# A change to a kernel

A Trainium2 kernel in raw Bass. Each change is traced through the code before it is run; then its result is given, and at the end why.

## The inputs

From the reference program:

~~~python
D_MODEL = 2048
BATCH = 1
SEQ = 256
DEPTH = 2
DEC_BATCH = 8
DEC_SEQ = 4
PAST_LEN = 1024
PAGE_SIZE = 128
N_EVEN = (DEPTH + 1) // 2
N_ODD = DEPTH // 2
W_A = D_MODEL // 2
H_A = 8
DH_A = W_A // H_A
MOBA_BLOCK = 256
MOBA_TOPK = 3
Q_CHUNK = 16
W_B = D_MODEL // 2
POOL_WINDOWS = (2, 4, 8, 16)
N_POOL = len(POOL_WINDOWS)
GW_B = W_B // N_POOL
POOL_HIST = max(POOL_WINDOWS) - 1
W_C = D_MODEL
H_C = 8
DH_C = W_C // H_C
MLSTM_CHUNK = 64
F_BIAS = 3.0
EPS = 1e-6
kernel_name = 'moba_pool_mlstm_hybrid_step'
_drawn_inputs = setup_inputs
def setup_inputs(seed: int = 0) -> dict:
    key = jax.random.key(seed)
    ks = jax.random.split(key, 24)
    f32 = jnp.float32
    n_pages = PAST_LEN // PAGE_SIZE
    n_used = DEC_BATCH * n_pages
    n_phys = n_used + max(1, n_used // 4)
    page_table = jax.random.permutation(ks[0], n_phys)[:n_used].reshape(DEC_BATCH, n_pages).astype(jnp.int32)
    nrm = lambda k, shp, s=1.0: jax.random.normal(k, shp, f32) * s
    return {
        'x_prompt': nrm(ks[1], (BATCH, SEQ, D_MODEL)),
        'x_sample': nrm(ks[2], (DEC_BATCH, DEC_SEQ, D_MODEL)),
        'cache_k': nrm(ks[3], (N_EVEN, n_phys, PAGE_SIZE, H_A, DH_A)),
        'cache_v': nrm(ks[4], (N_EVEN, n_phys, PAGE_SIZE, H_A, DH_A)),
        'state_pool': nrm(ks[5], (N_EVEN, DEC_BATCH, POOL_HIST, W_B)),
        'state_C': nrm(ks[6], (N_ODD, DEC_BATCH, H_C, DH_C, DH_C), DH_C ** -0.5),
        'state_n': nrm(ks[7], (N_ODD, DEC_BATCH, H_C, DH_C), 0.5),
        'state_m': nrm(ks[8], (N_ODD, DEC_BATCH, H_C), 0.5),
        'page_table': page_table,
        'c_prompt': nrm(ks[9], (BATCH, D_MODEL)),
        'c_sample': nrm(ks[10], (DEC_BATCH, D_MODEL)),
        'ada_w': nrm(ks[11], (DEPTH, D_MODEL, 3 * D_MODEL), 0.5 * D_MODEL ** -0.5),
        'ada_b': nrm(ks[12], (DEPTH, 3 * D_MODEL), 0.01),
        'norm_pre': 1.0 + nrm(ks[13], (DEPTH, D_MODEL), 0.05),
        'norm_post': 1.0 + nrm(ks[14], (DEPTH, D_MODEL), 0.05),
        'w_in_even': nrm(ks[15], (N_EVEN, D_MODEL, 4 * W_A + 2 * W_B), D_MODEL ** -0.5),
        'pool_w': nrm(ks[16], (N_EVEN, N_POOL, GW_B, GW_B), GW_B ** -0.5),
        'pool_scale': 1.0 + nrm(ks[17], (N_EVEN, W_B), 0.1),
        'w_out_even': nrm(ks[18], (N_EVEN, W_A + W_B, D_MODEL), (W_A + W_B) ** -0.5),
        'w_in_odd': nrm(ks[19], (N_ODD, D_MODEL, 5 * W_C + 2 * H_C), D_MODEL ** -0.5),
        'b_igate': nrm(ks[20], (N_ODD, H_C), 0.1),
        'b_fgate': F_BIAS + nrm(ks[21], (N_ODD, H_C), 0.5),
        'head_norm': 1.0 + nrm(ks[22], (N_ODD, W_C), 0.05),
        'w_out_odd': nrm(ks[23], (N_ODD, W_C, D_MODEL), W_C ** -0.5),
    }
def setup_inputs(seed=0):
    import zlib
    import numpy as np
    out = dict(_drawn_inputs(seed))
    spreads = {}
    factors = {}
    for name, (base, spread) in spreads.items():
        noise = np.random.default_rng([zlib.crc32(name.encode()), seed]).standard_normal(out[name].shape)
        drawn = base * np.exp(spread * noise) if base else spread * noise
        out[name] = __import__('jax').numpy.asarray(drawn.astype(out[name].dtype))
    for name, factor in factors.items():
        out[name] = (out[name] * factor).astype(out[name].dtype)
    return out
~~~

## The kernel

This version passes the check below. Parts that the changes do not touch are left out, as marked.

~~~python
import math
from contextlib import ExitStack, contextmanager
import concourse.bass as bass
from concourse import mybir
F32 = mybir.dt.float32
F32R = mybir.dt.float32r
I32 = mybir.dt.int32
ALU = mybir.AluOpType
ACT = mybir.ActivationFunctionType
AX = mybir.AxisListType
P = 128
D = 2048
KC = D // P
TP, SB, ST = 256, 8, 4
TS = SB * ST
NT = TP + TS
NC = 1 + SB
H = 8
DH = 128
WA = H * DH
PAGES, PAGE = 8, 128
PAST = PAGES * PAGE
# ... lines 23 to 25 left out
HIST = 15
GW = 256
DC = 256
EPS = 1e-6
# ... lines 30 to 38 stand in the diff
CONST = {}
_at = 0
for _n, _w in (("ident", P), ("dist", 384), ("slope", H), ("cneg", 384), ("sbias", PAST), ("own", SB * TS), ("sneg", TS),
# ... lines 42 to 45 left out
def slab_plan():
    first, slot, uses, before = {}, [], [], []
    last, count = {}, {}
    for name, kind in PHASES:
        first[name] = len(slot)
        for s in SLOTS_FOR[kind] * TRIPS[kind]:
# ... lines 52 to 70 left out
def trunk_kernel(nc, A, OUT):
    first, slot, uses, before = slab_plan()
    ctx = ExitStack()
    with ctx:
        def sb(name, shape, dt=F32):
            return ctx.enter_context(nc.sbuf_tensor(name, shape, dt))
        def sem(name):
            return ctx.enter_context(nc.semaphore(name))
        wbuf = sb("wbuf", [P, 2, KC, GW])
# ... lines 80 to 83 left out
        xT = sb("xT", [P, KC, NT])
        yT = sb("yT", [P, KC, NT])
# ... lines 86 to 89 left out
        scT = sb("scT", [P, KC, NC])
        rstd = sb("rstd", [P, NT])
# ... lines 92 to 107 left out
            def take(self, rows, *dims):
                n = math.prod(dims)
                ap = arena[0:rows, self.at:self.at + n]
                self.at += n
                assert self.at <= arena_words, self.at
                if len(dims) == 2:
                    return ap.rearrange("p (a b) -> p a b", b=dims[1])
                if len(dims) == 3:
                    return ap.rearrange("p (a b c) -> p a b c", b=dims[1], c=dims[2])
                return ap
        bank = [ctx.enter_context(nc.psum_tensor(f"bank{i}", [P, 512], F32)) for i in range(4)]
        pair = [ctx.enter_context(nc.psum_tensor(f"pair{i}", [P, 1024], F32)) for i in range(2)]
        bank += [pair[0][:, 0:512], pair[0][:, 512:1024], pair[1][:, 0:512], pair[1][:, 512:1024]]
        proj = bank[0:2]
        w_loaded = [[sem(f"w_loaded{s}{half}") for half in "ab"] for s in range(2)]
        hi_ready = sem("hi_ready")
        lo_ready = sem("lo_ready")
# ... lines 125 to 127 left out
        proj_free = sem("proj_free")
        act_order, dve_order = sem("act_order"), sem("dve_order")
        phase_met = sem("phase_met")
        small_loaded = sem("small_loaded")
        ptab_loaded = sem("ptab_loaded")
        stored = sem("stored")
        block = ctx.enter_context(nc.Block())
        pe, act, dve, pool, sp = nc.tensor, nc.scalar, nc.vector, nc.gpsimd, nc.sync
        class Own:
# ... lines 137 to 156 left out
            def turns(self, start, end, **per):
                with self.eng.Fori(start, end) as i:
                    self.turn = ((i - start) if start else i, per)
                    for name, c in self.counts.items():
                        c.enter(*self.turn_of(name))
                    yield i
                    did = {n: c.k for n, c in self.counts.items() if c.k}
                    assert did == per, f"a turn raises {did}"
                    for c in self.counts.values():
                        c.leave(end - start)
                    self.turn = None
        AO, VO = Own(act, act_order), Own(dve, dve_order)
        def apart(eng):
            eng.wait_ge(small_loaded, 16 * N_SMALL)
        n_store = [0]
        def store(out, in_, slow=False):
            n_store[0] += 1
            act.dma_start(out, in_, allow_slow_non_contiguous=slow).then_inc(stored, 16)
        S = {}
# ... lines 176 to 182 stand in the diff
        signals("ga_exp", "gb_exp", "scores", "x_max", "p_exp", "p_ready", "pt_turned",
                "pt_read", "ktok_turned", "ktok_read", "vtok_turned", "vtok_read", "att_out", "att_read")
        signals("hist_turned", "hist_read", "u_turned", "u_read", "d_ready", "pool_out", "pool_read", "pool_loaded")
        signals("qk_kept", "silu_gb", "gate_done", "cp_stored", "kt_turned", "kt_read_act", "kt_read_dve", "s_scores", "s_read", "s_max", "s_exp", "s_ready", "s_turned", "s_pt", "s_out", "s_out_read", "qm_ready", "v_used", "s_rows", "s_rows_read")
        k_loaded = [sem(f"k_loaded{s}") for s in range(KD)]
        v_loaded = [sem(f"v_loaded{s}") for s in range(VD)]
        signals("gate_sums", "g_ln", "gl_ready", "rows_ready", "cw_turned", "cw_read", "wg_loaded", "sn_loaded",
                "m0_loaded", "gx")
        signals("rm", "nm_bc", "kt_t", "kt_r", "vt_t", "vt_r", "st", "e_in", "e_exp", "w_ready", "bc2", "bc2_r",
# ... lines 192 to 194 left out
        c_stored = [sem(f"c_stored{s}") for s in range(8)]
        signals("y_turned", "y_read")
        def wview(w):
            return w.rearrange("(kc p) n -> p kc n", p=P)
        w_ada = [wview(A["ada_w"][l, :, :]) for l in range(2)]
        w_even = wview(A["w_in_even"][0, :, :])
        w_out = [wview(A["w_out_even"][0, :, :]), wview(A["w_out_odd"][0, :, :])]
        w_odd = wview(A["w_in_odd"][0, :, :])
        kpage = A["cache_k"][0].rearrange("g t h d -> t g (h d)")
        vpage = A["cache_v"][0].rearrange("g t h d -> t g (h d)")
        stateC = A["state_C"][0].rearrange("b h (v p) d -> p b h v d", p=P)
        outC = OUT["C_sample"][0].rearrange("b h (v p) d -> p b h v d", p=P)
        EVEN_COL = [j * WA for j in range(6)]
        ODD_COL = [0, D, 2 * D, 3 * D, 4 * D]
# ... lines 209 to 219 stand in the diff
        early_at = ar.at
        ar.at = mod_at
        sq = ar.take(P, KC, NT)
        ar = Arena()
# ... lines 224 to 226 left out
        vtok_s = ar.take(TS, WA)
        sample_at = ar.at
        gbs = ar.take(P, 8, NT)
        even_common = ar.at
        ktok_s = ar.take(TS, WA)
# ... lines 232 to 242 left out
        ar.at = even_common
        hist = ar.take(120, WA)
# ... lines 245 to 247 left out
        dT = ar.take(P, 2, NT)
        pw = ar.take(P, 8, GW)
# ... lines 250 to 256 stand in the diff
        XW = PAST + TS
        sx = [ar.take(TS, XW)]
        pT = ar.take(P, 9 * TS)
        so = ar.take(TS, WA)
        sstat = ar.take(TS, 16)
        ar = Arena()
        cring = ar.take(P, 8, 2 * DC)
# ... lines 264 to 294 left out
        ar.at = early_at
# ... lines 296 to 298 left out
        ar.at = mod_at
        gr.update({n: ar.take(H, NT) for n in ("ig", "lf", "t1", "b", "c", "M")})
        ar.at = e_at
# ... lines 302 to 305 left out
        split_before, split_first, n_split = [], {}, 0
# ... lines 307 to 315 left out
        def load_slab(n, src, turns=0):
            for half in range(2):
                b = before[n]
                if b is not None and kind_of[b] == "ada":
                    sp.wait_ge(proj_ready, turns * 4 + (2 * b + half + 1))
                elif b is not None:
                    sp.wait_ge(lo_ready, turns * (4 * len(SLOTS_FOR[kind_of[b]])) + (4 * split_before[b] + 2 * (half + 1)))
                sp.dma_start(wbuf[:, slot[n], 8 * half:8 * half + 8, :], src[:, 8 * half:8 * half + 8, :]).then_inc(w_loaded[slot[n]][half], 16)
        def load_first(name, source):
            for j in range(len(SLOTS_FOR[KINDS[name]])):
                load_slab(first[name] + j, source(0, j))
# ... lines 327 to 336 left out
        def load_odd():
            base, per = first["odd"], 5
            for j in range(per):
                load_slab(base + j, cols(w_odd, ODD_COL[j]))
                if j == 2:
                    sp.wait_ge(phase_met, 12)
                    for b in range(SB):
                        sp.dma_start(cring[:, b, :].rearrange("p (v d) -> p v d", v=2), stateC[:, b, 0, :, :]).then_inc(c_loaded[b], 16)
            with sp.Fori(1, H) as h:
                for j in range(per):
                    load_slab(base + per + j, cols(w_odd, h * GW + ODD_COL[j]), h - 1)
                    if j == 3:
                        for b in range(SB):
                            sp.wait_ge(c_stored[b], h * 16)
                            sp.dma_start(cring[:, b, :].rearrange("p (v d) -> p v d", v=2),
                                         stateC[:, b, bass.ds(h, 1), :, :].rearrange("p h v d -> p (h v) d")).then_inc(c_loaded[b], 16)
        @block.sync
        def _(eng):
# ... lines 355 to 362 stand in the diff
                    if not (first_turn and j < depth):
                        sp.wait_ge(freed, b * (PAGES * per_page) + (j + 1 - depth) * per_page)
                    page = sp.value_load(ptab[0:1, bass.ds(b * PAGES + j, 1)], min_val=0, max_val=79)
                    sp.dma_start(ring[:, j % depth, :], cache[:, bass.ds(page, 1), :].rearrange("t g x -> t (g x)"))\
# ... lines 367 to 377 stand in the diff
            load_phase("out1", lambda i, j: cols(w_out[1], i * (2 * GW) + j * GW))
        @block.gpsimd
        def _(eng):
            with pool.Fori(0, H) as h:
                for b in range(SB):
                    pool.wait_ge(S["c_new"], h * SB + (b + 1))
                    pool.dma_start(outC[:, b, bass.ds(h, 1), :, :].rearrange("p h v d -> p (h v) d"),
                                   cring[:, b, :].rearrange("p (v d) -> p v d", v=2)).then_inc(c_stored[b], 16)
            for b in range(SB):
                pool.wait_ge(c_stored[b], 16 * H)
        def slab_count(n0, i, per_phase, j):
            return i * per_phase + (n0 + j)
        def turn(out, in_, rows, width):
            return pe.transpose(out, in_, ident[0:rows, 0:rows])
        @block.tensor
        def _(eng):
            def product(phase, i, j):
                per, n = len(SLOTS_FOR[KINDS[phase]]), first[phase] + j
                for q in range(4):
                    pe.wait_ge(h_lo_ready, 4 * in_phase[phase] + q + 1)
                    pe.wait_ge(lo_ready, quarter(phase, i, j, q))
                    for mt in range(2):
                        if q == 0:
                            pe.wait_ge(proj_free, i * (2 * per) + (2 * n + mt + PF - 1))
# ... lines 402 to 411 left out
            def product_c(phase, i, j):
                n = first[phase] + j
                s = slot[n]
                for kc in range(KC):
                    if kc % 8 == 0:
                        pe.wait_ge(w_loaded[s][kc // 8], i * 16 + 16 * uses[n])
                    if kc == 0:
                        pe.wait_ge(proj_free, i * 4 + (2 * n + PF - 2))
                    last = pe.matmul(proj[j][0:NC, 0:GW], scT[:, kc, :], wbuf[:, s, kc, :], start=kc == 0, stop=kc == KC - 1)
                    if kc % 8 == 7:
                        last.then_inc(proj_ready, 1)
            def turn_mod(l):
                pe.wait_ge(proj_free, 2 * (first[f"ada{l}"] + 2 * TRIPS["ada"]) + PF)
                for c in range(48):
                    last = turn(bank[2][:, c * NC:(c + 1) * NC], mod_rows[l][:, c * P:(c + 1) * P], NC, P)
                last.then_inc(S["mod_turned"], 1)
            def wait_read(phase, i, j):
                pe.wait_ge(proj_free, i * (2 * len(SLOTS_FOR[KINDS[phase]])) + (2 * (first[phase] + j) + 2 + PF))
            def sum_squares(key, t):
                for q in range(4):
                    pe.wait_ge(S["x_squared"], 4 * norm[key] + q + 1)
                    for c in range(4 * q, 4 * q + 4):
                        last = pe.matmul(bank[4][:, 0:NT], ones[:, :], t[:, c, :], start=c == 0, stop=c == KC - 1)
                last.then_inc(S["x_summed"], 1)
            def meet(own_last, value):
                pe.wait_ge(own_last, value)
                pe.sem_inc(phase_met, 1)
# ... lines 439 to 444 stand in the diff
                b = bank[6 + c % 2]
# ... lines 446 to 459 stand in the diff
            meet(S["mod_turned"], 1)
            pe.wait_ge(phase_met, 3)
            with pe.Fori(0, TRIPS["even"]) as g:
                product("even", g, 0)
                product("even", g, 1)
                product("even", g, 2)
                wait_read("even", g, 1)
# ... lines 467 to 481 left out
                for hh in range(2):
                    pe.wait_ge(S["p_ready"], g * 2 + (hh + 1))
                    for k in range(3):
                        last = turn(bank[6 + hh][:, k * P:(k + 1) * P], xs[hh][:, k * P:(k + 1) * P], P, P)
                    last.then_inc(S["pt_turned"], 1)
                product("even", g, 5)
# ... lines 488 to 492 left out
                    last = pe.matmul(bank[2][:, hh * TP + P:(hh + 1) * TP], v[:, 1, :], pts[hh][:, TP:384], start=False, stop=True,
                                     skip_group_check=True)
# ... lines 495 to 509 stand in the diff
                    pe.wait_ge(S["hist_read"], 2)
                if g == 1:
# ... lines 512 to 520 left out
            pe.wait_ge(phase_met, 9)
            def turn_page(b, j):
                pe.wait_ge(k_loaded[j % KD], b * (16 * PAGES // KD) + 16 * (j // KD + 1))
                pe.wait_ge(S["kt_read_act"], b * PAGES + (j + 1))
                pe.wait_ge(S["kt_read_dve"], b * PAGES + (j + 1))
                for hh in range(2):
                    for h in range(4):
                        last = turn(bank[hh][:, h * P:(h + 1) * P], kring[:, j % KD, (4 * hh + h) * P:(4 * hh + h + 1) * P], P, P)
                    last.then_inc(S["kt_turned"], 1)
            def sample_scores(b):
# ... lines 531 to 533 left out
                for j in range(PAGES):
                    pe.wait_ge(S["kt_read_act"], b * PAGES + (j + 2))
                    pe.wait_ge(S["kt_read_dve"], b * PAGES + (j + 2))
# ... lines 537 to 544 left out
            def sample_values(b):
# ... lines 546 to 550 left out
                turn(bank[3][0:TS, PAGES * TS:(PAGES + 1) * TS], sx[0][:, PAST:XW], TS, TS).then_inc(S["s_turned"], 1)
                pe.wait_ge(S["s_pt"], b + 1)
                for j in range(PAGES):
                    pe.wait_ge(v_loaded[j % VD], b * (16 * PAGES // VD) + 16 * (j // VD + 1))
# ... lines 555 to 573 left out
            pe.wait_ge(phase_met, 12)
# ... lines 575 to 577 left out
            sum_squares("post0", sq)
            pe.wait_ge(proj_free, 2 * first["ada1"] + PF)
            with pe.Fori(0, TRIPS["ada"] // 2) as i:
                for j in range(2):
                    product_c("ada1", i, j)
            sum_squares("pre1", yT)
            with pe.Fori(TRIPS["ada"] // 2, TRIPS["ada"]) as i:
                for j in range(2):
                    product_c("ada1", i, j)
            turn_mod(1)
            pe.wait_ge(S["wg_loaded"], 16)
            pe.wait_ge(S["sn_loaded"], 16)
# ... lines 590 to 598 stand in the diff
            for k, r in enumerate((gr["c"], gr["w"])):
                for s in range(3):
                    n = P if s < 2 else TS
                    last = turn(bank[5][0:n, 24 * k + 8 * s:24 * k + 8 * s + 8], r[:, s * P:s * P + n], H, n)
            last.then_inc(S["cw_turned"], 1)
            pe.wait_ge(S["cw_read"], 1)
            with pe.Fori(0, H) as h:
                product("odd", h, 0)
# ... lines 607 to 612 left out
                wait_read("odd", h, 1)
# ... lines 614 to 626 left out
                wait_read("odd", h, 2)
# ... lines 628 to 712 left out
            for dc in range(2):
                turn(bank[4][0:64, dc * P:(dc + 1) * P], nnew[:, dc, :], P, 64)
                last = turn(bank[2][0:H, dc * P:(dc + 1) * P], nprm[:, dc, :], P, H)
            last.then_inc(S["n_turned"], 1)
            with pe.Fori(0, TRIPS["out"]) as i:
# ... lines 718 to 727 stand in the diff
                    last = turn(bank[5 + k % 2][0:rows_, c * P:(c + 1) * P], xT[:, 4 * f + c, tc * P:tc * P + rows_], P, rows_)
                last.then_inc(S["y_turned"], 1)
        @block.scalar
        def _(eng):
            A1 = AO.link
            def high(phase, i, j, quarters):
                n = first[phase] + j
                s = slot[n]
                for q in quarters:
                    act.wait_ge(w_loaded[s][q // 2], i * (16 * SLOTS_FOR[KINDS[phase]].count(s)) + 16 * uses[n])
                    act.wait_ge(unit_used, quarter(phase, i, j, q))
                    A1(act.activation(w_hi[:, q, :, :], wbuf[:, s, 4 * q:4 * q + 4, :], ACT.Copy), hi_ready)
# ... lines 740 to 749 left out
            def high_h(phase, ready=None):
                for q in range(4):
                    if ready:
                        ready(q)
                    A1(act.activation(h_hi[:, 4 * q:4 * q + 4, :], yT[:, 4 * q:4 * q + 4, :], ACT.Copy), h_hi_ready)
            def squares(key, src, dst):
                for q in range(4):
                    A1(act.activation(dst[:, 4 * q:4 * q + 4, :], src[:, 4 * q:4 * q + 4, :], ACT.Square), S["x_squared"])
            def root(key, summed, n):
                act.wait_ge(S["x_summed"], norm[key] + 1)
                A1(act.activation(rstd[:, :], summed, ACT.Ln, bias=eps, scale=1.0 / n))
                A1(act.activation(rstd[:, :], rstd[:, :], ACT.Exp, scale=-0.5), S["x_rstd"])
# ... lines 762 to 769 stand in the diff
            act.dma_start(prow[64:72, 1, :], A["pool_scale"].rearrange("l (c p) -> (l c) p", p=P)).then_inc(small_loaded, 16)
# ... lines 771 to 798 stand in the diff
            kout = OUT["k_prompt"][0, 0].rearrange("(c p) h d -> p c (h d)", p=P)
            vout = OUT["v_prompt"][0, 0].rearrange("(c p) h d -> p c (h d)", p=P)
            with AO.turns(0, TRIPS["even"], hi_ready=24, proj_free=12, ktok_read=1, vtok_read=1, ga_exp=1, gb_exp=1, p_exp=2, pt_read=2, act_order=8) as g:
                act.wait_ge(S["qk_kept"], g + 1)
                evacuate("even", g, 0, into(zq))
                evacuate("even", g, 1, into(zk))
                evacuate("even", g, 2, into(zv))
                def tokens(tok, tok_s, turned, read, out):
                    act.wait_ge(S[turned], g + 1)
                    act.wait_ge(stored, g * 32 + (16 if tok is ktok else 32))
                    A1(act.activation(tok[:, :, :].rearrange("p a n -> p (a n)"), bank[4][:, :], ACT.Copy))
                    A1(act.activation(tok_s[:, bass.ds(g * GW, GW)], bank[5][0:TS, 0:GW], ACT.Copy), S[read])
                    act.dma_start(out[:, :, bass.ds(g * GW, GW)], tok[:, :, :]).then_inc(stored, 16)
# ... lines 812 to 837 left out
            even_stored = 16 * 2 * TRIPS["even"] + 16
            act.wait_ge(stored, even_stored)
            for name, tok in (("k_sample", ktok_s), ("v_sample", vtok_s)):
                store(OUT[name][0].rearrange("b t h d -> (b t) (h d)"), tok[:, :])
            act.wait_ge(stored, even_stored + 32)
            act.sem_inc(phase_met, 1)
            act.wait_ge(phase_met, 6)
            act.dma_start(hist[:, :], A["state_pool"][0].rearrange("b j c -> (b j) c")).then_inc(S["pool_loaded"], 16)
            act.dma_start(pw[:, :, :], A["pool_w"][0].rearrange("g (c p) d -> p (g c) d", p=P)).then_inc(S["pool_loaded"], 16)
            store(OUT["pool_sample"][0][:, 0:HIST - ST, :], A["state_pool"][0][:, ST:HIST, :])
            act.wait_ge(S["u_turned"], 1)
# ... lines 849 to 853 left out
            act.wait_ge(stored, even_stored + 32 + 16 * (2 + SB))
            act.sem_inc(phase_met, 1)
            act.wait_ge(phase_met, 9)
            def halves(b):
                for j in range(PAGES):
                    act.wait_ge(S["kt_turned"], b * (2 * PAGES) + (2 * j + 1))
# ... lines 860 to 873 left out
            act.sem_inc(phase_met, 1)
            act.wait_ge(phase_met, 12)
            act.dma_start(wg[:, :, :], w_odd[:, :, 5 * D:5 * D + 2 * H]).then_inc(S["wg_loaded"], 16)
            act.dma_start(snin[:, :], A["state_n"][0].rearrange("b h d -> (b h) d")).then_inc(S["sn_loaded"], 16)
            act.dma_start(gr["w"][:, 0:SB], A["state_m"][0].rearrange("b h -> h b"), allow_slow_non_contiguous=True).then_inc(S["m0_loaded"], 16)
            def read_mix(phase):
                def outs(i, j):
                    return lambda mt, b: A1(act.activation(yT[:, bass.ds(i * 4 + (2 * j + mt), 1), :].rearrange("p a t -> p (a t)"), b[:, 0:NT], ACT.Copy), proj_free)
                with AO.turns(0, TRIPS["out"] - 1, proj_free=4, hi_ready=8) as i:
                    for j in range(2):
                        evacuate(phase, i, j, outs(i, j))
                i = TRIPS["out"] - 1
                for j in range(2):
                    evacuate(phase, i, j, outs(i, j), more=j == 0)
            high_h("out0")
            read_mix("out0")
            squares("post0", yT, sq)
            root("post0", bank[4][:, 0:NT], D)
# ... lines 892 to 906 stand in the diff
            act.wait_ge(S["gl_ready"], 1)
            A1(act.activation(rows[:, NT:3 * NT], rows[:, NT:3 * NT], ACT.Exp))
            A1(act.activation(gr["w"][:, :], gr["w"][:, :], ACT.Exp), S["rows_ready"])
            store(OUT["m_prompt"][0].rearrange("a h -> h a"), gr["t1"][:, TP - 1:TP])
            store(OUT["m_sample"][0].rearrange("b h -> h b"), gr["t1"][:, TP:NT].rearrange("h (b t) -> h b t", t=ST)[:, :, ST - 1], slow=True)
            act.wait_ge(stored, even_stored + 16 * n_store[0])
            n_store.append(even_stored + 16 * n_store[0])
            cp_stored = S["cp_stored"]
            with AO.turns(0, H, hi_ready=20, hs_squared=1, proj_free=10, kt_r=1, vt_r=1, e_exp=1, bc2_r=1, smp_r=1, ct_r=SB, ns_read=1, cp_read=1, act_order=4) as h:
                for j, z in enumerate((oz["q"], oz["k"])):
                    evacuate("odd", h, j, lambda mt, b: A1(act.activation(z[:, mt, :], b[:, 0:NT], ACT.Copy, scale=KSCALE if j else 1.0), proj_free))
# ... lines 918 to 949 left out
                A1(act.activation(hsq[:, :, :], yT[:, bass.ds(h * 2, 2), :], ACT.Square), S["hs_squared"])
# ... lines 951 to 953 left out
            high_h("out1", lambda q: act.wait_ge(S["hs_done"], 2 * q + 2))
# ... lines 955 to 957 left out
            store(OUT["n_sample"][0].rearrange("b h d -> (b h) d"), nout[:, :, :].rearrange("p a n -> p (a n)"))
            store(OUT["n_prompt"][0, 0], npout[:, :, :].rearrange("p a n -> p (a n)"))
# ... lines 960 to 972 stand in the diff
            act.wait_ge(stored, even_stored + 16 * n_store[0])
            act.wait_ge(cp_stored, 16 * H + 16)
        @block.vector
        def _(eng):
            V1 = VO.link
            def wide(ap, n):
                return ap.unsqueeze(2).broadcast_to([ap.shape[0], ap.shape[1], n])
            def over(ap, n):
                return ap.unsqueeze(1).broadcast_to([ap.shape[0], n, ap.shape[1]])
# ... lines 982 to 988 stand in the diff
                    dve.wait_ge(hi_ready, quarter(phase, i, j, q))
                    V1(dve.tensor_tensor(w_lo[:, q, :, :], wbuf[:, s, 4 * q:4 * q + 4, :], w_hi[:, q, :, :].bitcast(F32), ALU.subtract), lo_ready)
            def low_h(phase, q):
                dve.wait_ge(h_hi_ready, 4 * in_phase[phase] + q + 1)
                c = slice(4 * q, 4 * q + 4)
                V1(dve.tensor_tensor(h_lo[:, c, :], yT[:, c, :], h_hi[:, c, :].bitcast(F32), ALU.subtract), h_lo_ready)
            def low_mix_rest(phase):
                with VO.turns(0, TRIPS["out"] - 1, lo_ready=8) as i:
                    low(phase, i, 1)
                    low(phase, i + 1, 0)
                low(phase, TRIPS["out"] - 1, 1)
            def prepare(l):
                dve.wait_ge(S["mod_turned"], l + 1)
                m = modT[:, 48 * l:48 * (l + 1), :]
                V1(dve.tensor_tensor(m, bank[2][:, 0:48 * NC].rearrange("p (c n) -> p c n", n=NC), wide(adab[:, 48 * l:48 * (l + 1)], NC), ALU.add))
# ... lines 1004 to 1027 stand in the diff
            V1(dve.memset(ones[:, :], 1.0), S["ones_set"])
            dve.wait_ge(S["prm_turned"], 1)
            V1(dve.tensor_copy(prm[:, :], bank[5][:, 0:184]))
            dve.wait_ge(S["c_exp"], 1)
# ... lines 1032 to 1047 stand in the diff
                low("even", g, 2)
                dve.wait_ge(proj_free, g * 12 + (2 * first["even"] + 4 + PF))
                V1(dve.tensor_copy(qTs[:, bass.ds(g * 2, 2), :], zq[:, :, TP:NT]))
                V1(dve.tensor_copy(kTs[:, bass.ds(g * 2, 2), :], zk[:, :, TP:NT]), S["qk_kept"])
                low("even", g, 3)
                for hh in range(2):
                    dve.wait_ge(S["scores"], g * 2 + (hh + 1))
                    V1(dve.scalar_tensor_tensor(out=xs[hh][:, :], in0=const("dist"), scalar=const("slope")[:, bass.ds(g * 2 + hh, 1)],
                                                in1=bank[2 + hh][:, 0:384], op0=ALU.mult, op1=ALU.add))
# ... lines 1057 to 1079 left out
            dve.sem_inc(phase_met, 1)
            dve.wait_ge(phase_met, 6)
# ... lines 1082 to 1093 left out
            for g, w in enumerate(WINDOWS):
# ... lines 1095 to 1115 left out
                if g == 0:
                    dve.wait_ge(S["u_turned"], 1)
# ... lines 1118 to 1120 left out
            dve.sem_inc(phase_met, 1)
            dve.wait_ge(phase_met, 9)
# ... lines 1123 to 1127 left out
            def scores_of(b, first_turn):
# ... lines 1129 to 1131 left out
                for j in range(PAGES):
                    dve.wait_ge(S["kt_turned"], b * (2 * PAGES) + (2 * j + 2))
# ... lines 1134 to 1166 left out
            dve.sem_inc(phase_met, 1)
            dve.wait_ge(phase_met, 12)
            dve.wait_ge(S["m0_loaded"], 16)
            V1(dve.memset(m0[:, 0:TP], 0.0))
            V1(dve.tensor_copy(m0[:, TP:NT].rearrange("h (b t) -> h b t", t=ST), wide(gr["w"][:, 0:SB], ST)))
            for q in range(4):
# ... lines 1173 to 1182 stand in the diff
            V1(dve.scalar_tensor_tensor(out=gr["M"][:, :], in0=gr["t1"][:, :], scalar=-1.0, in1=gr["t1"][:, :], op0=ALU.mult, op1=ALU.max), S["gx"])
            dve.wait_ge(S["g_ln"], 1)
            V1(dve.scalar_tensor_tensor(out=gr["lf"][:, :], in0=gr["t1"][:, :], scalar=0.0, in1=gr["w"][:, :], op0=ALU.min, op1=ALU.subtract))
            V1(dve.tensor_tensor_scan(gr["b"][:, :], const("keep", H), gr["lf"][:, :], 0.0, ALU.mult, ALU.add))
            V1(dve.tensor_tensor(gr["c"][:, :], gr["ig"][:, :], gr["b"][:, :], ALU.subtract))
            V1(dve.tensor_tensor_scan(gr["M"][:, :], const("cut", H), gr["c"][:, :], 0.0, ALU.add, ALU.max))
            V1(dve.tensor_tensor(gr["M"][:, :], gr["M"][:, :], m0[:, :], ALU.max))
            V1(dve.tensor_tensor(gr["t1"][:, :], gr["b"][:, :], gr["M"][:, :], ALU.add))
# ... lines 1191 to 1203 left out
            dve.wait_ge(stored, n_store[1])
# ... lines 1205 to 1214 left out
            with VO.turns(0, H, lo_ready=20, hs_read=1, rm=1, wc_ready=1, e_in=1, kw_ready=1, w_ready=1, qi_ready=1, km_ready=SB, ws_ready=1, c_new=SB,
# ... lines 1216 to 1265 left out
                dve.wait_ge(proj_free, h * 10 + (2 * first["odd"] + 8 + PF))
# ... lines 1267 to 1273 left out
                dve.wait_ge(proj_free, h * 10 + (2 * first["odd"] + 10 + PF))
# ... lines 1275 to 1345 left out
~~~

## The check

Each version is built for the chip and then run in the instruction-level simulator with its race detector on. The run must end, and the outputs must be finite and agree with the reference within bounds. A version can fail by a data race, a semaphore race, a deadlock, NaN or inf, wrong values, a read of memory that it has not written, or a refusal by the build. The simulator fills memory that was never written with NaN and refuses most reads of bytes that still belong to an earlier tile.

## Change 1, to the kernel above

~~~diff
--- before.py
+++ after.py
@@ -30,9 +30,9 @@
 BIG = 1e30
 SCALE = DH ** -0.5
 KSCALE = DC ** -0.5
-KD, VD = 4, 2
+KD, VD = 4, 4
 PF = 4
-N_SMALL = 12
+N_SMALL = 10
 SLOTS_FOR = dict(ada=(0, 1), even=(0, 1, 0, 1, 0, 1), out=(0, 1), odd=(0, 1, 0, 1, 0))
 TRIPS = dict(ada=12, even=4, out=4, odd=8)
 PHASES = (("ada0", "ada"), ("even", "even"), ("out0", "out"), ("ada1", "ada"), ("odd", "odd"), ("out1", "out"))
@@ -176,7 +176,7 @@
         def signals(*names):
             for n in names:
                 S[n] = sem(n)
-        signals("c_exp", "c_silu", "c_turned", "c_read", "prm_turned", "x_turned", "x_read", "ones_set")
+        signals("x_loaded", "c_exp", "c_silu", "c_turned", "c_read", "prm_turned", "x_turned", "x_read", "ones_set")
         signals("x_squared", "x_summed", "x_rstd", "norm_done")
         norm = dict(pre0=0, post0=1, pre1=2, post1=3)
         signals("mod_turned")
@@ -209,11 +209,12 @@
         ar = Arena()
         xin = ar.take(P, 2, D)
         xsin = ar.take(TS, D)
+        rows_at = ar.at
+        mod_rows = [ar.take(NC, 3 * D)]
+        prow = ar.take(P, 2, P)
+        ar.at = rows_at
         cin = ar.take(NC, D)
         cexp = ar.take(NC, D)
-        prow = ar.take(P, 2, P)
-        ar.at = 0
-        mod_rows = [ar.take(NC, 3 * D)]
         mod_at = 4096 + 576
         ar.at = mod_at
         mod_rows.append(ar.take(NC, 3 * D))
@@ -250,7 +251,7 @@
         utok = ar.take(HIST, WA)
         ustok = ar.take(TS, WA)
         ar.at = sample_at
-        kring = ar.take(P, KD, WA)
+        kring = wbuf[:, 1, :, :].rearrange("p k n -> p (k n)").rearrange("p (a b) -> p a b", a=KD)
         vring = ar.take(P, VD, WA)
         ktp = [ar.take(P, 2, 512) for _ in range(2)]
         qm = [ar.take(P, H * (TS + ST))]
@@ -355,8 +356,8 @@
             load_phase("ada0", lambda i, j: cols(w_ada[0], i * (2 * GW) + j * GW))
             load_phase("even", lambda i, j: cols(w_even, i * GW + EVEN_COL[j]))
             out0_source = lambda i, j: cols(w_out[0], i * (2 * GW) + j * GW)
-            load_first("out0", out0_source)
-            sp.wait_ge(phase_met, 9)
+            load_slab(first["out0"], out0_source(0, 0))
+            sp.wait_ge(lo_ready, 4 * split_before[first["out0"]])
             sp.wait_ge(ptab_loaded, 16)
             def load_pages(b, ring, depth, cache, loaded, freed, per_page, first_turn):
                 for j in range(PAGES):
@@ -367,11 +368,14 @@
                       .then_inc(loaded[j % depth], 16)
             load_pages(0, kring, KD, kpage, k_loaded, S["kt_turned"], 2, True)
             load_pages(1, kring, KD, kpage, k_loaded, S["kt_turned"], 2, False)
+            sp.wait_ge(phase_met, 9)
             load_pages(0, vring, VD, vpage, v_loaded, S["v_used"], 1, True)
             with sp.Fori(2, SB) as b:
                 load_pages(b, kring, KD, kpage, k_loaded, S["kt_turned"], 2, False)
                 load_pages(b - 1, vring, VD, vpage, v_loaded, S["v_used"], 1, False)
             load_pages(SB - 1, vring, VD, vpage, v_loaded, S["v_used"], 1, False)
+            sp.wait_ge(S["kt_turned"], 2 * PAGES * SB)
+            load_slab(first["out0"] + 1, out0_source(0, 1))
             load_rest("out0", out0_source)
             load_phase("ada1", lambda i, j: cols(w_ada[1], i * (2 * GW) + j * GW))
             load_odd()
@@ -439,6 +443,15 @@
             pe.wait_ge(small_loaded, 16 * N_SMALL)
             turn(bank[5][:, 0:96], prow[0:96, 0, :], 96, P)
             turn(bank[5][:, 96:184], prow[0:88, 1, :], 88, P).then_inc(S["prm_turned"], 1)
+            pe.wait_ge(S["c_silu"], 1)
+            for c in range(KC):
+                last = turn(bank[2][:, c * NC:(c + 1) * NC], cin[:, c * P:(c + 1) * P], NC, P)
+            last.then_inc(S["c_turned"], 1)
+            pe.wait_ge(S["c_read"], 1)
+            with pe.Fori(0, TRIPS["ada"] // 2) as i:
+                for j in range(2):
+                    product_c("ada0", i, j)
+            pe.wait_ge(S["x_loaded"], 32)
             for c in range(KC):
                 if c >= 2:
                     pe.wait_ge(S["x_read"], c - 1)
@@ -446,14 +459,12 @@
                 turn(b[:, 0:P], xin[:, 0, c * P:(c + 1) * P], P, P)
                 turn(b[:, P:2 * P], xin[:, 1, c * P:(c + 1) * P], P, P)
                 turn(b[:, TP:NT], xsin[:, c * P:(c + 1) * P], TS, P).then_inc(S["x_turned"], 1)
-            pe.wait_ge(S["c_silu"], 1)
-            for c in range(KC):
-                last = turn(bank[2][:, c * NC:(c + 1) * NC], cin[:, c * P:(c + 1) * P], NC, P)
-            last.then_inc(S["c_turned"], 1)
             pe.wait_ge(S["ones_set"], 1)
+            with pe.Fori(TRIPS["ada"] // 2, TRIPS["ada"] - 2) as i:
+                for j in range(2):
+                    product_c("ada0", i, j)
             sum_squares("pre0", yT)
-            pe.wait_ge(S["c_read"], 1)
-            with pe.Fori(0, TRIPS["ada"]) as i:
+            with pe.Fori(TRIPS["ada"] - 2, TRIPS["ada"]) as i:
                 for j in range(2):
                     product_c("ada0", i, j)
             turn_mod(0)
@@ -495,15 +506,15 @@
                 last.then_inc(S["att_out"], 1)
             meet(S["att_out"], TRIPS["even"])
             pe.wait_ge(phase_met, 6)
+            for c in range(8):
+                turn(pair[0][0:HIST, c * P:(c + 1) * P], yT[:, 8 + c, TP - HIST:TP], P, HIST)
+                last = turn(pair[1][0:TS, c * P:(c + 1) * P], yT[:, 8 + c, TP:NT], P, TS)
+            last.then_inc(S["u_turned"], 1)
             pe.wait_ge(S["pool_loaded"], 32)
             for c in range(8):
                 b = bank[2 + c // 4]
                 last = turn(b[:, (c % 4) * 120:(c % 4 + 1) * 120], hist[:, c * P:(c + 1) * P], 120, P)
             last.then_inc(S["hist_turned"], 1)
-            for c in range(8):
-                turn(pair[0][0:HIST, c * P:(c + 1) * P], yT[:, 8 + c, TP - HIST:TP], P, HIST)
-                last = turn(pair[1][0:TS, c * P:(c + 1) * P], yT[:, 8 + c, TP:NT], P, TS)
-            last.then_inc(S["u_turned"], 1)
             for g in range(4):
                 pe.wait_ge(S["d_ready"], g + 1)
                 if g == 0:
@@ -590,9 +601,10 @@
             for dc in range(2):
                 last = turn(bank[4][:, dc * 64:(dc + 1) * 64], snin[:, dc * P:(dc + 1) * P], 64, P)
             last
-            pe.wait_ge(S["norm_done"], norm["pre1"] + 1)
-            for k in range(2):
-                for kc in range(KC):
+            for kc in range(KC):
+                if kc % 4 == 0:
+                    pe.wait_ge(S["norm_done"], 4 * norm["pre1"] + kc // 4 + 1)
+                for k in range(2):
                     last = pe.matmul(bank[2 + k][0:H, 0:NT], wg[:, kc, k * H:(k + 1) * H], yT[:, kc, :], start=kc == 0, stop=kc == KC - 1)
             last.then_inc(S["gate_sums"], 1)
             pe.wait_ge(S["rows_ready"], 1)
@@ -718,10 +730,10 @@
                 for j in range(2):
                     product("out1", i, j)
             sum_squares("post1", sq)
-            pe.wait_ge(S["norm_done"], norm["post1"] + 1)
             for k in range(12):
-                tc, f = k // 4, k % 4
+                f, tc = k // 3, k % 3
                 rows_ = P if tc < 2 else TS
+                pe.wait_ge(S["norm_done"], 4 * norm["post1"] + f + 1)
                 if k >= 2:
                     pe.wait_ge(S["y_read"], k - 1)
                 for c in range(4):
@@ -762,8 +774,6 @@
             act.dma_start(cin[0:1, :], A["c_prompt"]).then_inc(small_loaded, 16)
             act.dma_start(cin[1:NC, :], A["c_sample"]).then_inc(small_loaded, 16)
             act.dma_start(cst[:, :], A["constants"]).then_inc(small_loaded, 16)
-            act.dma_start(xin[:, :, :], A["x_prompt"][0].rearrange("(c p) d -> p c d", p=P)).then_inc(small_loaded, 16)
-            act.dma_start(xsin[:, :], A["x_sample"].rearrange("b t d -> (b t) d")).then_inc(small_loaded, 16)
             act.dma_start(prow[0:96, 0, :], A["ada_b"].rearrange("l (c p) -> (l c) p", p=P)).then_inc(small_loaded, 16)
             act.dma_start(prow[0:32, 1, :], A["norm_pre"].rearrange("l (c p) -> (l c) p", p=P)).then_inc(small_loaded, 16)
             act.dma_start(prow[32:64, 1, :], A["norm_post"].rearrange("l (c p) -> (l c) p", p=P)).then_inc(small_loaded, 16)
@@ -771,28 +781,36 @@
             act.dma_start(prow[72:88, 1, :], A["head_norm"].rearrange("l (c p) -> (l c) p", p=P)).then_inc(small_loaded, 16)
             act.dma_start(bif[:, 0:1], A["b_igate"].rearrange("a h -> h a")).then_inc(small_loaded, 16)
             act.dma_start(bif[:, 1:2], A["b_fgate"].rearrange("a h -> h a")).then_inc(small_loaded, 16)
+            act.dma_start(xin[:, :, :], A["x_prompt"][0].rearrange("(c p) d -> p c d", p=P)).then_inc(S["x_loaded"], 16)
+            act.dma_start(xsin[:, :], A["x_sample"].rearrange("b t d -> (b t) d")).then_inc(S["x_loaded"], 16)
             act.dma_start(ptab[:, :], A["page_table"].rearrange("b (g a) -> a (b g)", a=1)).then_inc(ptab_loaded, 16)
             for s, n in ((proj_free, PF), (S["kt_read_act"], 1), (S["cp_read"], 1), (S["hs_squared"], 1)):
                 AO.credit(s, n)
             act.sem_inc(unit_used, 4)
             act.wait_ge(small_loaded, 16 * N_SMALL)
             A1(act.activation(cexp[:, :], cin[:, :], ACT.Exp, scale=-1.0), S["c_exp"])
-            act.wait_ge(S["x_read"], KC)
-            squares("pre0", xT, yT)
-            root("pre0", bank[4][:, 0:NT], D)
             def read_mod(phase, layer, i, j):
                 n = first[phase] + j
                 act.wait_ge(proj_ready, i * 4 + (2 * n + 2))
                 for mt in range(2):
                     A1(act.activation(mod_rows[layer][:, bass.ds(i * (4 * P) + (2 * j + mt) * P, P)], proj[j][0:NC, mt * P:(mt + 1) * P], ACT.Copy),
                        proj_free)
-            with AO.turns(0, TRIPS["ada"], proj_free=4) as i:
+            half = TRIPS["ada"] // 2
+            with AO.turns(0, half, proj_free=4) as i:
+                for j in range(2):
+                    read_mod("ada0", 0, i, j)
+            act.wait_ge(S["x_read"], KC)
+            squares("pre0", xT, yT)
+            with AO.turns(half, TRIPS["ada"] - 2, proj_free=4) as i:
+                for j in range(2):
+                    read_mod("ada0", 0, i, j)
+            root("pre0", bank[4][:, 0:NT], D)
+            with AO.turns(TRIPS["ada"] - 2, TRIPS["ada"], proj_free=4) as i:
                 for j in range(2):
                     read_mod("ada0", 0, i, j)
             act.sem_inc(phase_met, 1)
             high("even", 0, 0, range(4))
-            act.wait_ge(S["norm_done"], norm["pre0"] + 1)
-            high_h("even")
+            high_h("even", lambda q: act.wait_ge(S["norm_done"], 4 * norm["pre0"] + q + 1))
             act.wait_ge(phase_met, 3)
             def into(z):
                 return lambda mt, b: A1(act.activation(z[:, mt, :], b[:, 0:NT], ACT.Copy), proj_free)
@@ -892,15 +910,14 @@
             with AO.turns(0, TRIPS["ada"] // 2, proj_free=4) as i:
                 for j in range(2):
                     read_mod("ada1", 1, i, j)
-            act.wait_ge(S["norm_done"], norm["post0"] + 1)
+            act.wait_ge(S["norm_done"], 4 * norm["post0"] + 4)
             squares("pre1", xT, yT)
             root("pre1", bank[4][:, 0:NT], D)
             with AO.turns(TRIPS["ada"] // 2, TRIPS["ada"], proj_free=4) as i:
                 for j in range(2):
                     read_mod("ada1", 1, i, j)
             high("odd", 0, 0, range(4))
-            act.wait_ge(S["norm_done"], norm["pre1"] + 1)
-            high_h("odd")
+            high_h("odd", lambda q: act.wait_ge(S["norm_done"], 4 * norm["pre1"] + q + 1))
             act.wait_ge(S["gx"], 1)
             A1(act.activation(gr["w"][:, :], gr["M"][:, :], ACT.Exp, scale=-1.0))
             A1(act.activation(gr["w"][:, :], gr["w"][:, :], ACT.Ln, bias=1.0), S["g_ln"])
@@ -960,13 +977,15 @@
             read_mix("out1")
             squares("post1", yT, sq)
             root("post1", bank[4][:, 0:NT], D)
-            act.wait_ge(S["norm_done"], norm["post1"] + 1)
             yout = [OUT["y_prompt"][0, 0:P, :], OUT["y_prompt"][0, P:TP, :], OUT["y_sample"].rearrange("b t d -> (b t) d")]
-            flat = [t[:, :, :].rearrange("p a t -> p (a t)") for t in (yT, sq)]
             for k in range(12):
-                tc, f = k // 4, k % 4
+                f, tc = k // 3, k % 3
                 n = P if tc < 2 else TS
-                stage = flat[k // 8][0:n, (k % 8) * 512:(k % 8 + 1) * 512]
+                if k < 9:
+                    stage = sq.rearrange("p a t -> p (a t)")[0:n, k * 512:(k + 1) * 512]
+                else:
+                    stage = cring[0:n, k - 9, :]
+                    act.wait_ge(c_stored[k - 9], 16 * H)
                 act.wait_ge(S["y_turned"], k + 1)
                 A1(act.activation(stage, bank[5 + k % 2][0:n, :], ACT.Copy), S["y_read"])
                 store(yout[tc][:, f * 512:(f + 1) * 512], stage)
@@ -982,7 +1001,7 @@
             def batches(t):
                 return t[:, :, TP:NT].rearrange("p c (b t) -> p c b t", t=ST)
             def by_batch(m):
-                return m[:, :, 1:NC].unsqueeze(3).broadcast_to([P, KC, SB, ST])
+                return m[:, :, 1:NC].unsqueeze(3).broadcast_to([P, m.shape[1], SB, ST])
             def low(phase, i, j):
                 s = slot[first[phase] + j]
                 for q in range(4):
@@ -1004,24 +1023,33 @@
                 V1(dve.scalar_tensor_tensor(out=m[:, 16:32, :], in0=m[:, 16:32, :], scalar=1.0, in1=wide(npre[:, 16 * l:16 * l + 16], NC),
                                             op0=ALU.add, op1=ALU.mult))
                 V1(dve.tensor_tensor(m[:, 32:48, :], m[:, 32:48, :], wide(npost[:, 16 * l:16 * l + 16], NC), ALU.mult))
-            def pre_norm(l):
+            def pre_norm(l, phase):
                 m = modT[:, 48 * l:48 * (l + 1), :]
                 dve.wait_ge(S["x_rstd"], norm[f"pre{l}"] + 1)
                 V1(dve.tensor_tensor(yT[:, :, :], xT[:, :, :], over(rstd[:, :], KC), ALU.mult))
+                low(phase, 0, 0)
                 prepare(l)
-                for c in range(KC):
-                    V1(dve.tensor_scalar(yT[:, c, 0:TP], yT[:, c, 0:TP], m[:, 16 + c, 0:1], m[:, c, 0:1], ALU.mult, ALU.add))
-                V1(dve.tensor_tensor(batches(yT), batches(yT), by_batch(m[:, 16:32, :]), ALU.mult))
-                V1(dve.tensor_tensor(batches(yT), batches(yT), by_batch(m[:, 0:16, :]), ALU.add), S["norm_done"])
+                for q in range(4):
+                    y = yT[:, 4 * q:4 * q + 4, :]
+                    for c in range(4 * q, 4 * q + 4):
+                        V1(dve.tensor_scalar(yT[:, c, 0:TP], yT[:, c, 0:TP], m[:, 16 + c, 0:1], m[:, c, 0:1], ALU.mult, ALU.add))
+                    V1(dve.tensor_tensor(batches(y), batches(y), by_batch(m[:, 16 + 4 * q:20 + 4 * q, :]), ALU.mult))
+                    V1(dve.tensor_tensor(batches(y), batches(y), by_batch(m[:, 4 * q:4 * q + 4, :]), ALU.add), S["norm_done"])
+                    if q:
+                        low_h(phase, q - 1)
+                low_h(phase, 3)
             def post_norm(l):
                 m = modT[:, 48 * l:48 * (l + 1), :]
                 dve.wait_ge(S["x_rstd"], norm[f"post{l}"] + 1)
-                V1(dve.tensor_tensor(yT[:, :, :], yT[:, :, :], over(rstd[:, :], KC), ALU.mult))
-                for c in range(KC):
-                    V1(dve.scalar_tensor_tensor(out=xT[:, c, 0:TP], in0=yT[:, c, 0:TP], scalar=m[:, 32 + c, 0:1], in1=xT[:, c, 0:TP],
-                                                op0=ALU.mult, op1=ALU.add))
-                V1(dve.tensor_tensor(batches(yT), batches(yT), by_batch(m[:, 32:48, :]), ALU.mult))
-                V1(dve.tensor_tensor(batches(xT), batches(xT), batches(yT), ALU.add), S["norm_done"])
+                for q in range(4):
+                    c4 = slice(4 * q, 4 * q + 4)
+                    y, x = yT[:, c4, :], xT[:, c4, :]
+                    V1(dve.tensor_tensor(y, y, over(rstd[:, :], 4), ALU.mult))
+                    for c in range(4 * q, 4 * q + 4):
+                        V1(dve.scalar_tensor_tensor(out=xT[:, c, 0:TP], in0=yT[:, c, 0:TP], scalar=m[:, 32 + c, 0:1], in1=xT[:, c, 0:TP],
+                                                    op0=ALU.mult, op1=ALU.add))
+                    V1(dve.tensor_tensor(batches(y), batches(y), by_batch(m[:, 32 + 4 * q:36 + 4 * q, :]), ALU.mult))
+                    V1(dve.tensor_tensor(batches(x), batches(x), batches(y), ALU.add), S["norm_done"])
             for s, n in ((S["att_read"], 1), (S["qk_kept"], 1), (S["silu_gb"], 1), (S["kt_read_dve"], 1), (S["s_read"], 1), (S["s_out_read"], 1),
                          (S["num_read"], 1), (S["den_read"], 1), (S["gate_done"], 1), (stored, 16), (S["cp_stored"], 16)):
                 VO.credit(s, n)
@@ -1032,16 +1060,13 @@
             V1(dve.tensor_scalar(cexp[:, :], cexp[:, :], 1.0, None, ALU.add))
             V1(dve.reciprocal(cexp[:, :], cexp[:, :]))
             V1(dve.tensor_tensor(cin[:, :], cin[:, :], cexp[:, :], ALU.mult), S["c_silu"])
+            dve.wait_ge(S["c_turned"], 1)
+            V1(dve.tensor_copy(scT[:, :, :].rearrange("p a n -> p (a n)"), bank[2][:, 0:KC * NC]), S["c_read"])
             for c in range(KC):
                 dve.wait_ge(S["x_turned"], c + 1)
                 V1(dve.tensor_copy(xT[:, c, :], bank[6 + c % 2][:, 0:NT]), S["x_read"])
-            dve.wait_ge(S["c_turned"], 1)
-            V1(dve.tensor_copy(scT[:, :, :].rearrange("p a n -> p (a n)"), bank[2][:, 0:KC * NC]), S["c_read"])
             dve.sem_inc(phase_met, 1)
-            low("even", 0, 0)
-            pre_norm(0)
-            for q in range(4):
-                low_h("even", q)
+            pre_norm(0, "even")
             dve.wait_ge(phase_met, 3)
             with VO.turns(0, TRIPS["even"], lo_ready=24, qk_kept=1, x_max=2, p_ready=2, silu_gb=1, att_read=1, dve_order=17) as g:
                 low("even", g, 1)
@@ -1173,10 +1198,7 @@
                 low_h("out0", q)
             low_mix_rest("out0")
             post_norm(0)
-            low("odd", 0, 0)
-            pre_norm(1)
-            for q in range(4):
-                low_h("odd", q)
+            pre_norm(1, "odd")
             dve.wait_ge(S["gate_sums"], 1)
             V1(dve.tensor_scalar(gr["ig"][:, :], bank[2][0:H, 0:NT], bif[:, 0:1], None, ALU.add))
             V1(dve.tensor_scalar(gr["t1"][:, :], bank[3][0:H, 0:NT], bif[:, 1:2], None, ALU.add))
~~~

### Trace

1. Hunks in diff order.
 - Constants: `VD` 2→4, `N_SMALL` 12→10. New semaphore `x_loaded`.
 - Arena: `mod_rows[0]` moves from 0 to `rows_at`, over `cin`/`cexp`; `prow` follows it. `kring` moves into `wbuf[:, 1]`.
 - Sync queue: only the first out0 slab is loaded early, K pages start before `phase_met` 9, and the second slab waits `kt_turned`.
 - PE: ada0 is split into trips 0–5, 6–9 and 10–11 around the x transposes; `u_turned` precedes `hist_turned`; gate sums go kc-outer; the final transposes run f-outer.
 - ACT: x loads move, ada0 reads are split, `norm_done` waits go per quarter, the output staging changes.
 - DVE: `by_batch` is generalised, `pre_norm`/`post_norm` go by quarter, `pre_norm` with `low` and `low_h` inside, `c_read` precedes the x copies.

2. `N_SMALL`. What remains on `small_loaded`: `cin` two, `cst` one, `prow` five (ada_b, norm_pre, norm_post, pool_scale, head_norm), `bif` two, so 10. The two removed go to `x_loaded`, reaching 32, and the only first reader of `xin`/`xsin` is the PE transpose behind `pe.wait_ge(S["x_loaded"], 32)`. Counts agree.

3. Arena words. `xin` 0–4096, `xsin` 4096–6144, `mod_rows[0]` 6144–12288, `prow` 12288–12544, `cin` 6144–8192, `cexp` 8192–10240. Could ACT overwrite `cin` while it is still read? `read_mod` waits `proj_ready`; its first increment follows `pe.wait_ge(S["c_read"], 1)`, which follows the PE's transposes of `cin`, which follow `c_silu`, the last DVE use of `cexp`. Closed. `xin` is live during the first six trips but no longer overlaps `mod_rows[0]`. `mod_rows[1]` (4672–10816) is written in ada1, after `turn_mod(0)` and the phase meetings. Whether 12544 fits turns on `arena_words`, a left-out line; other arenas hold a similar amount and the sample one shrinks by 2048, so no overrun can be shown.

4. Start-up deadlock? PE: c transposes, `c_read`, trips 0–5, x transposes, trips 6–9, `sum_squares`, trips 10–11. ACT: reads 0–5, waits `x_read` 16, squares, reads 6–9, root, reads 10–11. DVE: `c_silu`, `c_read`, then 16 x copies. PE's x transposes need DVE and the x loads, which ACT issues before its first wait. Trip 6 needs `proj_free` from trips already read. `sum_squares` needs `x_squared`, raised before ACT's reads 6–9. Root needs `x_summed`, which does not need trip 10. `ones_set` is raised at DVE's start. The chain runs through. The `Fori` index remains absolute in both `i * 4` waits, and `turns` uses `i - start`, as ada1's split already does.

5. PSUM at start-up. Projections use banks 0/1, c transposes bank 2, squares bank 4, `prow` bank 5, x banks 6/7. `turn_mod(0)` rewrites bank 2 after `c_read`. No two engines meet in a bank unordered.

6. `kring` in `wbuf`. Size 16·256 = 4096 = 4·1024 words, so the rearrange with `a=KD` holds. Slot 1's last even user is slab 47. The new wait is `4 * split_before[first["out0"]]`; out0 starts at slab 48 and 24 of those earlier are split, so it asks for 96. `low` reads `wbuf` after `hi_ready`, so 96 means both ACT and DVE are finished with slab 47; PE reads `w_hi`/`w_lo` there. Could ACT or DVE touch slot 1 again early? Loop counts are 24 per turn plus 4 before: 100, which is slab 48, slot 0, loaded before the wait. So 96 is reachable without slab 49.

7. Slab 49 overwrites `kring` after `kt_turned` ≥ 2·8·8 = 128, the last transpose. Each of those transposes awaited `k_loaded`, so the page DMAs have landed as well. Who needs slab 49? `read_mix("out0")`, after phase 12. No cycle. K loads before `phase_met` 9 touch only `wbuf`, and `load_pages(1)` needing kt_turned up to 24 is unchanged by the move, since `KD` is still 4 and PE needs only K pages for it if it did before.

8. V ring. Four slots; for j=4 of batch 0 the wait is `v_used` 1. For batch 1, j=0: 8+1−4 = 5, page 4 of batch 0, the last occupant of slot 0. `v_loaded` targets: b·32 + 16·(j//4+1), two loads per batch per semaphore. These hold, and `vring` loads still follow `phase_met` 9.

9. Pool order. PE issues `u_turned` into banks 4–7 after `phase_met` 6, hist into banks 2/3. ACT waits `u_turned` after starting the loads; `pool_loaded` needs no PE step. DVE keeps its own `u_turned` wait at g=0. The readers in lines 849–853 and 1082–1093 are left out; the printed waits are not weakened.

10. `norm_done` now rises 4 per norm: pre0 1–4, post0 5–8, pre1 9–12, post1 13–16. Waits: ACT `0+q+1`, 8, `8+q+1`; PE `8+kc//4+1`, `12+f+1`. Every printed use is converted.

11. `pre_norm` interleave. DVE issues quarter q, then `low_h(q-1)`, which needs ACT's `high_h(q-1)`, which needs norm count q, already raised. `low(phase, 0, 0)` needs `high`, placed on ACT before any norm wait and after `read_mod`; `prepare` needs `mod_turned`. No loop. In the odd case ACT's `squares("pre1")` waits 8, and DVE's rewrite of `yT` waits `x_rstd`, after PE's sum. Shapes: `over(rstd, 4)` gives [P,4,288]; `by_batch` now takes 4 from `m.shape[1]`.

12. Gate sums. The two accumulations are interleaved in one loop: does one `start` clear the other? They sit in banks 2 and 3, and the Trainium skill's PSUM page confines the clear to the output's own bank. Bank 2 was read by `prepare(1)` before count 9.

13. Final output. With norms by quarter, DVE still writes `yT` while ACT stages, and staging no longer uses `yT`. `sq` is 16·288 = 4608 = 9·512 words, so k=0–8 fill it exactly. Its PE readers ended before root's `x_summed`. k=9–11 use `cring` rows 0–2, 512 wide, behind `c_stored[k-9]` ≥ 128, the total of eight pool stores; those waited `c_new`, so the DVE writes are ordered too. All twelve stages are distinct. `xT` quarter f is read behind 13+f; indices f=k//3, tc=k%3 match on PE and ACT.

14. Weighing. No fault follows from a printed line. The riskiest access is the K-page DMA into `wbuf[:, 1]` before phase 9, closed by `sp.wait_ge(lo_ready, 4 * split_before[first["out0"]])` on one side and the `kt_turned` 128 wait on the other. Residual risk lies in `arena_words` and hidden lines. The forecast is a pass.

Verdict before the run: it passes the check (chance of passing: 86 in 100).

### Result

The version passed the check.

## Why change 1 passed

A near version failed with a semaphore race:

~~~text
SemaphoreRace: Activation (I-6482) waits for semaphore $116 stored >= 416, which can be met by Activation (I-6265) (incremented it to 384), Activation (I-6266) (incremented it to 400), Activation (I-6448) (incremented it to 416) and also by Activation (I-6472) (incremented it to 512), Activation (I-6476) (incremented it to 528), Activation (I-6480) (incremented it to 544): on hardware the wait may pass after either.
~~~

From that version to this one:

~~~diff
--- before.py
+++ after.py
@@ -978,16 +978,16 @@
             squares("post1", yT, sq)
             root("post1", bank[4][:, 0:NT], D)
-            stage_free = []
             yout = [OUT["y_prompt"][0, 0:P, :], OUT["y_prompt"][0, P:TP, :], OUT["y_sample"].rearrange("b t d -> (b t) d")]
             for k in range(12):
                 f, tc = k // 3, k % 3
                 n = P if tc < 2 else TS
-                stage = sq.rearrange("p a t -> p (a t)")[0:n, k % 9 * 512:(k % 9 + 1) * 512]
-                if k >= 9:
-                    act.wait_ge(stored, stage_free[k - 9])
+                if k < 9:
+                    stage = sq.rearrange("p a t -> p (a t)")[0:n, k * 512:(k + 1) * 512]
+                else:
+                    stage = cring[0:n, k - 9, :]
+                    act.wait_ge(c_stored[k - 9], 16 * H)
                 act.wait_ge(S["y_turned"], k + 1)
                 A1(act.activation(stage, bank[5 + k % 2][0:n, :], ACT.Copy), S["y_read"])
                 store(yout[tc][:, f * 512:(f + 1) * 512], stage)
-                stage_free.append(even_stored + 16 * n_store[0])
             act.wait_ge(stored, even_stored + 16 * n_store[0])
             act.wait_ge(cp_stored, 16 * H + 16)
~~~

The near version broke in the output staging. Twelve tiles of 512 words leave, while `sq` holds 16·288 = 4608 words, nine tiles, so three tiles need other space or a reuse.

The near version reused the first three places behind `act.wait_ge(stored, stage_free[k - 9])`. All the output stores raise the one semaphore `stored`. The message shows the wait for 416 while increments to 512, 528 and 544 have also been issued. Counting 16 per store, 416 to 544 is nine stores, so the wait is likely that of k = 9 for store k = 0, with k = 0 to 8 unconfirmed. Increments of later stores can fill the count before the first store's data has left. The Trainium skill's DMA page gives the rule: two DMAs in flight on one semaphore make an intermediate count meaningless. The message reports the same ambiguity; the effect on a chip is not run.

This version reuses nothing in `sq` and takes `cring[0:n, k - 9, :]` behind `act.wait_ge(c_stored[k - 9], 16 * H)`. Each `c_stored[b]` is raised only by the Pool queue's eight stores of that slot, so 128 is the full total and no later increment can stand in. The one wait on `stored` left in this block, at its end, asks for the total.

The trace in hindsight. The forecast was right. Step 13 decided the staging: nine tiles fill `sq` exactly, and the other three wait for 128 = 16·8, "the total of eight pool stores". It did not ask why an intermediate wait on `stored` would fail, and step 14 named the `wbuf[:, 1]` page loads as riskiest.

Step 13 is false in "`cring` rows 0–2": `k - 9` indexes the middle dimension, slots 0 to 2, over partitions 0:n. Step 11's "before any norm wait" holds for the even phase only: in the odd case ACT waits for `norm_done` 8 ahead of `high("odd", 0, 0, range(4))`, which is harmless because `post_norm(0)` raises 8 before `pre_norm(1, "odd")` starts.

Step 3's `arena_words` and step 9's unseen reader lines stayed open in the trace; the pass settles both for this build and simulator. Step 6's use of `split_before` and the PE operands, and step 7's "if it did before", also rested on lines left out.

To carry over. When a staging buffer is reused after DMA stores that share one semaphore, check that each wait asks for the total of every store issued so far, or that every increment it does not count is ordered after the wait or after the increments it counts, or that each slot has its own semaphore.
